# A change to a kernel

A Trainium2 kernel in Tile. Each change is traced through the code before it is run; then its result is given, and at the end why.

## The inputs

From the reference program:

~~~python
D_MODEL = 2048
BATCH = 1
SEQ = 256
DEPTH = 2
D_ATTN = D_MODEL
D_SSM = D_MODEL
D_MIX = D_ATTN + D_SSM
HEAD_DIM = 128
N_HEADS_ATTN = D_ATTN // HEAD_DIM
N_KV_GROUPS = 2
HEADS_PER_GROUP = N_HEADS_ATTN // N_KV_GROUPS
KV_WIDTH = N_KV_GROUPS * HEAD_DIM
CMP_BLOCK = 32
CMP_STRIDE = 16
CMP_RATIO = CMP_BLOCK // CMP_STRIDE
CMP_HIDDEN = 256
SLC_BLOCK = 64
N_SELECT = 16
WINDOW = 512
Q_BLOCK = 128
ROPE_THETA = 10000.0
NEG_INF = -1e30
SEL_FORCED = 1e4
SSM_HEAD_DIM = 64
N_HEADS_SSM = D_SSM // SSM_HEAD_DIM
N_SSM_GROUPS = 8
SSM_HEADS_PER_GROUP = N_HEADS_SSM // N_SSM_GROUPS
D_STATE = 128
CONV_WIDTH = 4
CONV_DIM = D_SSM + 2 * N_SSM_GROUPS * D_STATE
SSD_CHUNK = 256
PROJ_WIDTHS = (D_ATTN, KV_WIDTH, KV_WIDTH, KV_WIDTH, KV_WIDTH, KV_WIDTH, KV_WIDTH,
               3 * N_HEADS_ATTN, D_ATTN, CONV_DIM, N_HEADS_SSM, D_SSM)
D_PROJ = sum(PROJ_WIDTHS)
POS_OFFSET_MAX = 4096
kernel_name = "hymba_nsa_mamba2_hybrid"
_first_inputs = setup_inputs
~~~

The reference program's inputs, by name, type and shape:

~~~text
x: float32 [1, 256, 2048]
positions: int32 [1, 256]
norm_w: float32 [2, 2048]
w_in: float32 [2, 2048, 11856]
cmp_pe_k: float32 [2, 32, 128]
cmp_w1_k: float32 [2, 32, 128, 256]
cmp_w2_k: float32 [2, 256, 128]
cmp_pe_v: float32 [2, 32, 128]
cmp_w1_v: float32 [2, 32, 128, 256]
cmp_w2_v: float32 [2, 256, 128]
conv_w: float32 [2, 4, 4096]
conv_b: float32 [2, 4096]
dt_bias: float32 [2, 32]
a_log: float32 [2, 32]
d_skip: float32 [2, 32]
norm_attn_w: float32 [2, 2048]
norm_ssm_w: float32 [2, 2048]
w_out: float32 [2, 4096, 2048]
final_norm_w: float32 [2048]
~~~

## The kernel

This version passes the check below.

~~~python
from contextlib import ExitStack
import numpy as np
import concourse.bacc as bacc
import concourse.bass as bass
import concourse.tile as tile
from concourse import mybir
from concourse._compat import with_exitstack
from concourse.bass_utils import run_bass_kernel_spmd
F32 = mybir.dt.float32
F32R = mybir.dt.float32r
I32 = mybir.dt.int32
AF = mybir.ActivationFunctionType
OP = mybir.AluOpType
SEQ, DM, DEPTH = 256, 2048, 2
NK = DM // 128
EPS = 1e-6
NEG = -1e30
O_Q, O_KC, O_VC, O_KS, O_VS, O_KW, O_VW = 0, 2048, 2304, 2560, 2816, 3072, 3328
O_GATE, O_ZA, O_X, O_B, O_C, O_DT, O_ZS = 3584, 3632, 5680, 7728, 8752, 9776, 9808
P_NW, P_CW, P_CB, P_DS, P_NA, P_NS = 0, 16, 144, 176, 192, 208
P_PE, P_DTB, P_AL, P_FN, NP_ = 224, 288, 320, 352, 368
C_ID, C_MK, C_M2, C_CM, C_RV, C_E, C_I4, C_IF, C_SG, NC_ = 0, 128, 512, 768, 800, 801, 833, 865, 866, 867
def coltiles():
    t = [("gd", 0)]
    for g in range(8):
        t += [("C", g), ("B", g), ("x", 2 * g), ("x", 2 * g + 1), ("z", 2 * g), ("z", 2 * g + 1)]
    t += [("kc", 0), ("kc", 1), ("vc", 0), ("vc", 1)]
    t += [("ks", 0), ("kw", 0), ("ks", 1), ("kw", 1), ("q", 0), ("q", 1)]
    t += [("vs", 0), ("vw", 0), ("vs", 1), ("vw", 1)]
    for p in range(8):
        if p < 7:
            t += [("q", 2 * p + 2), ("q", 2 * p + 3)]
        t += [("za", 2 * p), ("za", 2 * p + 1)]
    return t
COL0 = {"C": O_C, "B": O_B, "x": O_X, "z": O_ZS, "kc": O_KC, "vc": O_VC, "ks": O_KS,
        "kw": O_KW, "vs": O_VS, "vw": O_VW, "q": O_Q, "za": O_ZA}
def items():
    out = []
    n = 0
    s = None
    for kind, i in coltiles():
        for hf in range(2):
            out.append(("p", kind, i, hf))
            if kind == "kc" and s is None:
                s = 0
            if s is not None:
                s += 1
                while n < 32 and s > 7 and n < (s - 7) * 32 // 13:
                    out.append(("w", n // 16, n % 16))
                    n += 1
    tail = out[-4:]
    del out[-4:]
    for half in range(2):
        for d in range(NK):
            out += [("o", d, 2 - 2 * half, half), ("o", d, 3 - 2 * half, half)]
            if half == 0 and d == 1:
                out += tail
    return out
ITEMS = items()
WITEMS = [it for it in ITEMS if it[0] != "w"]
NS = len(WITEMS)
NW1 = 32
@with_exitstack
def body(ctx: ExitStack, tc: tile.TileContext, wst, w1, xin, pos, w2, par, con, y):
    nc = tc.nc
    ACT, DVE, PE, POOL = nc.scalar, nc.vector, nc.tensor, nc.gpsimd
    NR, NH, NL, LH, LL = 5, 4, 4, 2, 2
    pp = ctx.enter_context(tc.tile_pool(name="pp", bufs=1))
    qq = ctx.enter_context(tc.tile_pool(name="qq", bufs=1, space=bass.MemoryType.PSUM))
    ctx.enter_context(tc.manual_schedule())
    cnt = [0]
    def sb(shape, tag, dt=F32, bufs=1):
        cnt[0] += 1
        return pp.tile(shape, dt, tag=tag, name=f"{tag}_{cnt[0]}", bufs=bufs)
    def pst(tag, shape=(128, 512), bufs=1):
        cnt[0] += 1
        return qq.tile(list(shape), F32, tag=tag, name=f"p{tag}_{cnt[0]}", bufs=bufs)
    def act(out, in_, f=AF.Copy, **kw):
        ACT.activation(out, in_, f, **kw)
    def tt(out, a, b, op):
        DVE.tensor_tensor(out, a, b, op=op)
    def stt(out, a, s, b, op0, op1):
        DVE.scalar_tensor_tensor(out, a, s, b, op0=op0, op1=op1)
    def f(ap):
        return ap.bitcast(F32)
    def lo(out, full, hi):
        tt(out, full, f(hi), OP.subtract)
    def mm(out, lhsT, rhs, start, stop):
        PE.matmul(out, lhsT, rhs, start=start, stop=stop, skip_group_check=True)
    def mm3(out, ah, al, bh, bl, start, stop):
        mm(out, ah, bh, start, False)
        mm(out, ah, bl, False, False)
        mm(out, al, bh, False, stop)
    raw, hi_t, lo_t = {}, {}, {}
    state = {"dma": 0, "hi": 0, "lo": 0}
    def pump_dma():
        while state["dma"] < min(state["lo"] + NR, DEPTH * NS):
            d = state["dma"]
            raw[d] = sb([128, 1024], "wr", bufs=NR)
            nc.sync.dma_start(raw[d], wst[d])
            state["dma"] += 1
    def split(i):
        while state["hi"] < min(i + LH + 1, DEPTH * NS):
            j = state["hi"]
            state["hi"] += 1
            hi_t[j] = sb([128, 1024], "wh", F32R, bufs=NH)
            act(hi_t[j], raw[j])
        while state["lo"] < min(i + LL + 1, DEPTH * NS):
            j = state["lo"]
            state["lo"] += 1
            lo_t[j] = sb([128, 1024], "wl", F32R, bufs=NL)
            lo(lo_t[j], raw[j], hi_t[j])
            pump_dma()
    xT = sb([128, NK, SEQ], "xT")
    cst = sb([128, NC_], "con")
    prm = sb([128, NP_], "par")
    attn = sb([128, NK, SEQ], "att")
    reg = attn.rearrange("p a b -> p (a b)")
    posi = sb([128, SEQ], "sin").bitcast(I32)
    nc.gpsimd.dma_start(posi, bass.AP(tensor=pos.tensor, offset=pos.offset, ap=[[0, 128], [1, SEQ]]))
    def pump_one():
        d = state["dma"]
        raw[d] = sb([128, 1024], "wr", bufs=NR)
        nc.sync.dma_start(raw[d], wst[d])
        state["dma"] += 1
    pump_one()
    nc.sync.dma_start(prm, par[0])
    for c in range(4):
        nc.sync.dma_start(xT[:, 4 * c:4 * c + 4], xin[:, 4 * c:4 * c + 4])
        if c in (0, 2):
            pump_one()
    nc.sync.dma_start(cst, con)
    pump_dma()
    ident = cst[:, C_ID:C_ID + 128]
    mk3 = cst[:, C_MK:C_MK + 384]
    ones = cst[:, C_MK + 128:C_MK + 256]
    tri = cst[:, C_MK:C_MK + 128]
    m2 = cst[:, C_M2:C_M2 + 256].rearrange("p (a b) -> p a b", a=2)
    cm = cst[:, C_CM:C_CM + 32].rearrange("p (a b) -> p a b", a=2)
    rv = cst[:, C_RV:C_RV + 1]
    i4 = cst[:, C_I4:C_I4 + 32]
    eps = sb([128, 1], "eps")
    DVE.memset(eps, EPS)
    sq = [None]
    cosT = sb([128, SEQ], "cos")
    sinT = [None]
    def rope_tables():
        for _ in range(40):
            yield
        x, r = (sb([128, 512], "Q", bufs=2) for _ in range(2))
        ang, n, r = x[:, 0:256], x[:, 256:512], r[:, 0:256]
        DVE.tensor_copy(ang, posi)
        sinT[0] = sn = sb([128, SEQ], "sin")
        yield
        DVE.tensor_scalar(ang, ang, cst[:, C_IF:C_IF + 1], None, op0=OP.mult)
        MG = 12582912.0
        DVE.tensor_scalar(n, ang, float(np.float32(1 / (2 * np.pi))), MG, op0=OP.mult, op1=OP.add)
        DVE.tensor_scalar(n, n, -MG, None, op0=OP.add)
        yield
        rest = 2 * np.pi
        parts = []
        for bits in (7, 12, 12, 24):
            e = np.floor(np.log2(abs(rest)))
            q = 2.0 ** (e - bits + 1)
            c = np.round(rest / q) * q if bits < 24 else float(np.float32(rest))
            parts.append(float(c))
            rest -= c
        src = ang
        for c in parts:
            stt(r, n, -c, src, OP.mult, OP.add)
            src = r
        PI = float(np.nextafter(np.float32(np.pi), np.float32(0)))
        DVE.tensor_scalar(r, r, PI, -PI, op0=OP.min, op1=OP.max)
        yield
        act(sn, r, AF.Sin)
        act(ang, r, AF.Sin, scale=0.5)
        yield
        tt(ang, ang, ang, OP.mult)
        DVE.tensor_scalar(cosT, ang, -2.0, 1.0, op0=OP.mult, op1=OP.add)
        DVE.tensor_scalar(sn, sn, cst[:, C_SG:C_SG + 1], None, op0=OP.mult)
    eR = sb([64, 32], "eR", F32R)
    KT = [sb([128, 2, 2, 272], f"KT{g}", F32R) for g in range(2)]
    VC = [sb([96, 128], f"VC{g}", F32R) for g in range(2)]
    PC = [None]
    for t in KT:
        POOL.memset(f(t[:, :, 0, 256:272]), 0.0)
    for t in VC:
        POOL.memset(f(t), 0.0)
    cs = sb([128, 2, 32], "cs")
    dts = sb([128, 2, 32], "dts")
    gates = sb([128, 2, 48], "gates")
    def rms(srcs, n, v, y0):
        ps = pst("t", bufs=2)
        for j, a in enumerate(srcs):
            mm(ps[:, :256], ones, a, j == 0, j == len(srcs) - 1)
        yield
        act(v, ps[:, :256], AF.Identity, scale=1.0 / n, bias=eps)
        act(y0, v, AF.Ln)
        act(y0, y0, AF.Exp, scale=-0.5)
        yield
        stt(v, v, -0.5, y0, OP.mult, OP.mult)
        tt(v, v, y0, OP.mult)
        stt(v, v, 1.5, y0, OP.add, OP.mult)
    def sumsq(x_ap, first):
        if first:
            sq[0] = sb([128, 256], "SQ")
            act(sq[0], x_ap, AF.Square)
        else:
            t = sb([128, 256], "ev")
            act(t, x_ap, AF.Square)
            POOL.tensor_tensor(sq[0], sq[0], t, op=OP.add)
    sides = []
    pending = []
    def tick():
        for s in list(sides):
            try:
                next(s)
            except StopIteration:
                sides.remove(s)
    def after(fn):
        pending.append(fn)
    rr = [None]
    def rmul(dst):
        POOL.tensor_tensor(dst, dst, rr[0], op=OP.mult)
    def evac(ps, dst, mul=True):
        t = sb([128, 256], "ev")
        act(t, ps[:, 256:512])
        tt(dst, ps[:, :256], t, OP.add)
        if mul:
            rmul(dst)
    def scaled(src, wcol, dst):
        act(dst[:, :256], src, scale=wcol)
        stt(dst[:, 256:], src, wcol, f(dst[:, :256]), OP.mult, OP.subtract)
    def rope(u, c, s):
        n = u.shape[-1]
        t = sb([128, 256], "rt")
        t = t[:, :n] if len(u.shape) == 2 else t[:, :u.shape[1] * n].rearrange("p (a b) -> p a b", b=n)
        tt(t[0:64], u[64:128], s[64:128], OP.mult)
        tt(t[64:128], u[0:64], s[0:64], OP.mult)
        tt(u, u, c, OP.mult)
        tt(u, u, t, OP.add)
    wz = sb([128, 512], "za", F32R)
    POOL.memset(f(wz), 0.0)
    pz = pst("b1")
    for _ in range(14):
        mm(pz, wz[:, 0:128], wz, True, True)
    h = [None] * NK
    split(-LH)
    for k in range(NK):
        if k == 8:
            split(1 - LH)
        h[k] = sb([128, 512], f"h{k}", F32R)
        scaled(xT[:, k], prm[:, P_NW + k:P_NW + k + 1], h[k])
    def first_sums():
        for c in (1024, 2048, 3072):
            tt(reg[:, 0:1024], reg[:, 0:1024], reg[:, c:c + 1024], OP.add)
            yield
        tt(reg[:, 0:512], reg[:, 0:512], reg[:, 512:1024], OP.add)
    sqs = [reg[:, 0:256], reg[:, 256:512]]
    for L in range(DEPTH):
        hn, sn = "hs"[L % 2], "sh"[L % 2]
        nxt = [None] * NK
        ms = [None] * NK
        V = [[None] * 2 for _ in range(2)]
        C = {}
        w1t = []
        def pump_w1(n):
            while len(w1t) < min(n, NW1):
                t = sb([128, 2, 256], "V", bufs=4)
                nc.sync.dma_start(t, w1[L * NW1 + len(w1t)])
                w1t.append(t)
        def gd_side(G):
            while not rr:
                yield
            rmul(G)
            if L == 0:
                act(eR, cst[0:64, C_E:C_E + 32])
            yield
            if L == 0:
                sides.append(rope_tables())
            yield
            ps = pst("t", bufs=2).rearrange("p (a b) -> p a b", a=4)
            for b in range(2):
                PE.transpose(ps[:, b, :], G[:, b * 128:b * 128 + 128], ident)
            yield
            x, e, z, q = (reg[:, 3584 + 64 * j:3648 + 64 * j].rearrange("p (a b) -> p a b", a=2) for j in range(4))
            ea = reg[:, 3840:3872]
            tt(x, ps[:, 0:2, 64:96], prm[:, None, P_DTB:P_DTB + 32].to_broadcast([128, 2, 32]), OP.add)
            act(gates, ps[:, 0:2, 0:48], AF.Exp, scale=-1.0)
            stt(e, x, -1.0, x, OP.mult, OP.max)
            yield
            act(e, e, AF.Exp, scale=-1.0)
            act(ea, prm[:, P_AL:P_AL + 32], AF.Exp)
            yield
            DVE.tensor_scalar(gates, gates, 1.0, None, op0=OP.add)
            DVE.reciprocal(gates, gates)
            gv = gates.rearrange("p a (h b) -> p a h b", b=3)
            DVE.tensor_scalar(gv[:, 0, :, 0], gv[:, 0, :, 0], rv, None, op0=OP.mult)
            yield
            DVE.tensor_scalar(z, e, 2.0, None, op0=OP.add)
            DVE.reciprocal(z, z)
            tt(z, z, e, OP.mult)
            tt(e, z, z, OP.mult)
            DVE.tensor_scalar(q, e, 1.0 / 15, None, op0=OP.mult)
            for k in (13, 11, 9, 7, 5, 3):
                stt(q, q, 1.0 / k, e, OP.add, OP.mult)
            stt(q, q, 1.0, z, OP.add, OP.mult)
            DVE.tensor_scalar(q, q, 2.0, None, op0=OP.mult)
            stt(dts, x, 0.0, q, OP.max, OP.add)
            stt(z, dts, -1.0, ea[:, None, :].to_broadcast([128, 2, 32]), OP.mult, OP.mult)
            yield
            yield
            ps = pst("t", bufs=2)
            mm(ps[0:32, 0:256], z[:, 0, :], mk3[:, 0:256], True, False)
            mm(ps[0:32, 128:256], z[:, 1, :], tri, False, True)
            yield
            cT = sb([128, 256], "rt")[0:32]
            cum2 = C["cum2"] = sb([96, 512], "PC", F32R)[0:64, 0:256]
            act(cum2[0:32], ps[0:32, :256])
            act(cT, ps[0:32, :256])
            yield
            lo(cum2[32:64], cT, cum2[0:32])
            ps = pst("t", bufs=2)
            for b in range(2):
                PE.transpose(ps[:, b * 32:b * 32 + 32], cT[:, b * 128:b * 128 + 128], ident[0:32, 0:32])
            yield
            DVE.tensor_copy(cs, ps[:, 0:64].rearrange("p (a b) -> p a b", a=2))
        def conv_side(U, dst, ct):
            while not rr:
                yield
            rmul(U)
            yield
            w = prm[:, P_CW + 4 * ct:P_CW + 4 * ct + 4]
            DVE.tensor_scalar(dst, U, w[:, 3:4], prm[:, P_CB + ct:P_CB + ct + 1], op0=OP.mult, op1=OP.add)
            for tap in (2, 1, 0):
                s = 3 - tap
                stt(dst[:, s:], U[:, :256 - s], w[:, tap:tap + 1], dst[:, s:], OP.mult, OP.add)
        def ssm_side(g, CV):
            yield
            act(CV, CV, AF.Silu)
            yield
            yield
            cb = pst("b1")
            Bm, Cm = CV[:, 1], CV[:, 0]
            mm(cb[:, 0:256], Bm[:, 0:128], Cm, True, True)
            mm(cb[:, 256:384], Bm[:, 128:256], Cm[:, 128:256], True, True)
            px = pst("t", bufs=2).rearrange("p (b c) -> p b c", b=2)
            for b in range(2):
                for c in range(2):
                    PE.transpose(px[:, b, c * 128:c * 128 + 128], CV[:, 2 + c, b * 128:b * 128 + 128], ident)
            yield
            pc = pst("b2", (128, 1024)).rearrange("p (h l) -> p h l", h=4)
            for hh in range(4):
                mm(pc[:, hh], eR[:, 4 * g + hh:4 * g + hh + 1].to_broadcast([64, 128]), C["cum2"], True, True)
            E = sb([128, 1536], "B", bufs=2).rearrange("p (h l) -> p h l", h=4)
            cbm = reg[:, 1536:1920]
            tt(cbm, cb[:, :384], mk3, OP.mult)
            xdt = reg[:, 2048:2560].rearrange("p (b h c) -> p b h c", b=2, h=4)
            tt(xdt, px.rearrange("p b (h c) -> p b h c", h=4),
               dts[:, :, 4 * g:4 * g + 4, None].to_broadcast([128, 2, 4, 64]), OP.mult)
            yield
            for hh in range(4):
                c = 4 * g + hh
                act(E[:, hh, 0:256], pc[:, hh], AF.Relu, scale=-1.0, bias=cs[:, 0, c:c + 1])
                act(E[:, hh, 256:384], pc[:, hh, 128:256], AF.Relu, scale=-1.0, bias=cs[:, 1, c:c + 1])
                if hh == 1:
                    yield
            yield
            act(E, E, AF.Exp, scale=-1.0)
            yield
            tt(E, E, cbm[:, None, :].to_broadcast([128, 4, 384]), OP.mult)
            yield
            yield
            py = pst("o").rearrange("p (c l) -> p c l", c=2)
            for c in range(2):
                for j in range(2):
                    mm(py[64 * j:64 * j + 64, c], xdt[:, 0, 2 * c + j], E[:, 2 * c + j, 0:256], True, False)
                for j in range(2):
                    mm(py[64 * j:64 * j + 64, c, 128:256], xdt[:, 1, 2 * c + j], E[:, 2 * c + j, 256:384],
                       False, True)
            yield
            a = reg[:, 2560:3072].rearrange("p (c l) -> p c l", c=2)
            for c in range(2):
                stt(a[:, c], CV[:, 2 + c], prm[:, P_DS + 2 * g + c:P_DS + 2 * g + c + 1], py[:, c],
                    OP.mult, OP.add)
            tt(a, a, CV[:, 4:6], OP.mult)
            yield
            s = reg[:, 3072:3584].rearrange("p (c l) -> p c l", c=2)
            act(s, a, AF.Square)
            yield
            tt(s[:, 0], s[:, 0], s[:, 1], OP.add)
            yield
            yield
            m = reg[:, 3584:4096].rearrange("p (c l) -> p c l", c=2)
            r = s[:, 1]
            yield from rms([s[:, 0]], 256, r, m[:, 1])
            yield
            for c in range(2):
                k = 2 * g + c
                stt(m[:, c], a[:, c], prm[:, P_NS + k:P_NS + k + 1], r, OP.mult, OP.mult)
            yield
            for c in range(2):
                k = 2 * g + c
                ms[k] = sb([128, 512], f"{sn}{k}", F32R)
                act(ms[k][:, :256], m[:, c])
            yield
            for c in range(2):
                k = 2 * g + c
                lo(ms[k][:, 256:], m[:, c], ms[k][:, :256])
        def build_U(u, g, kv):
            U = C["U", kv]
            pe = prm[:, P_PE + 32 * kv:P_PE + 32 * kv + 32]
            yield
            DVE.tensor_copy(U[:, 16:32, g, 15], pe[:, 16:32])
            v = u.rearrange("p (c i) -> p i c", i=16)
            for r in range(2):
                n = 16 - r
                tt(U[:, r * 16:r * 16 + 16, g, 0:n], v[:, :, r:16],
                   pe[:, r * 16:r * 16 + 16, None].to_broadcast([128, 16, n]), OP.add)
        def cmp_side(kv, acc):
            s = sb([128, 256], "uu", bufs=3)
            act(s, acc[:, :256])
            yield
            yield
            ps = pst("t", bufs=2)
            for b in range(2):
                mm(ps[:, b * 32:b * 32 + 32], s[:, b * 128:b * 128 + 128], i4, True, True)
            yield
            hd = sb([128, 2, 32], "hd")
            act(hd, ps[:, 0:64].rearrange("p (a b) -> p a b", a=2), AF.Silu)
            yield
            yield
            wc = C["w2"][:, 2 * kv:2 * kv + 2]
            ps = pst("t", bufs=2)
            if kv == 0:
                for b in range(2):
                    mm(ps[:, 0:32], wc[:, b], hd[:, b], b == 0, b == 1)
                yield
                u = sb([128, 2, 16], "cu")
                act(u, ps[:, 0:32].rearrange("p (a b) -> p a b", a=2))
                bc = [t[:, None, 31::16].to_broadcast([128, 2, 15]) for t in (cosT, sinT[0])]
                rope(u[:, :, 0:15], bc[0], bc[1])
                yield
                for g in range(2):
                    act(KT[g][:, 0, 0, 256:271], u[:, g, 0:15])
                    lo(KT[g][:, 1, 0, 256:271], u[:, g, 0:15], KT[g][:, 0, 0, 256:271])
                C["kcmp"] = 1
            else:
                for g in range(2):
                    for b in range(2):
                        mm(ps[0:16, g * 128:g * 128 + 128], hd[:, b, g * 16:g * 16 + 16], wc[:, b],
                           b == 0, b == 1)
                yield
                for g in range(2):
                    act(VC[g][0:16], ps[0:16, g * 128:g * 128 + 128])
                    act(VC[g][32:48], ps[0:16, g * 128:g * 128 + 128])
                yield
                for g in range(2):
                    lo(VC[g][64:80], ps[0:16, g * 128:g * 128 + 128], VC[g][0:16])
                C["vcmp"] = 1
        def k_side(u, g, b):
            yield
            rope(u, cosT, sinT[0])
            yield
            u = u.rearrange("p (a b) -> p a b", a=2)
            c = slice(128 * b, 128 * b + 128)
            act(KT[g][:, 0, :, c], u)
            yield
            lo(KT[g][:, 1, :, c], u, KT[g][:, 0, :, c])
        def v_side(u, g, b):
            yield
            yield
            V[g][b] = sb([128, 2, 2, 128], "V", F32R, bufs=4)
            ps = pst("t", bufs=2)
            for t in range(2):
                PE.transpose(ps[:, t * 128:t * 128 + 128], u[:, t * 128:t * 128 + 128], ident)
            yield
            p3 = ps[:, 0:256].rearrange("p (a b) -> p a b", a=2)
            act(V[g][b][:, :, 0], p3)
            yield
            lo(V[g][b][:, :, 1], p3, V[g][b][:, :, 0])
            C["nv"] = C.get("nv", 0) + 1
        def q_side(u, Q, p):
            yield
            rope(u, cosT, sinT[0])
            yield
            act(Q[:, 0], u)
            yield
            lo(Q[:, 1], u, Q[:, 0])
            if p is not None:
                sides.append(att_side(p, (C["Q", 2 * p], C["Q", 2 * p + 1])))
        SC = -float(128 ** -0.5)
        def att_side(p, Q):
            g = p // 4
            kt = KT[g]
            while "w1v" not in C:
                yield
            S = sb([128, 2, 800], "A")
            nm = sb([128, 2, 2, 3], "nm", bufs=2)
            sm = sb([128, 2, 2, 3], "sm", bufs=2)
            def scores(hh):
                s0 = pst("b1")
                for i, (a, b) in enumerate(((0, 0), (0, 1), (1, 0))):
                    mm(s0[:, :272], Q[hh][:, a, 0:128], kt[:, b, 0, :], i == 0, i == 2)
                s1 = pst("b2", (128, 1024))
                for i, (a, b) in enumerate(((0, 0), (0, 1), (1, 0))):
                    mm(s1[:, 0:272], Q[hh][:, a, 128:256], kt[:, b, 0, :], i == 0, i == 2)
                    mm(s1[:, 512:768], Q[hh][:, a, 128:256], kt[:, b, 1, 0:256], i == 0, i == 2)
                return s0, s1.rearrange("p (a b) -> p a b", a=2)
            def views(hh):
                s = S[:, hh]
                return [s[:, 0:128], s[:, 128:256], s[:, 256:272],
                        s[:, 272:528].rearrange("p (a b) -> p a b", a=2),
                        s[:, 528:784].rearrange("p (a b) -> p a b", a=2), s[:, 784:800]]
            def ttr(o, i, m, acc):
                DVE.tensor_tensor_reduce(out=o, in0=i, in1=m, op0=OP.add, op1=OP.min, scale=SC,
                                         scalar=3e38, accum_out=acc)
            def masked(hh, s0, s1):
                v = views(hh)
                ins = [(s0[:, 0:128], m2[:, 1]), (s0[:, 128:256], m2[:, 1]), (s0[:, 256:272], cm[:, 0]),
                       (s1[:, :, 0:128], m2), (s1[:, :, 128:256], m2), (s1[:, 0, 256:272], cm[:, 1])]
                for j, (i, m) in enumerate(ins):
                    ttr(v[j], i, m, nm[:, hh, j // 3, j % 3:j % 3 + 1])
            def expo(hh):
                v = views(hh)
                for j in range(6):
                    act(v[j], v[j], AF.Exp, scale=-1.0, bias=nm[:, hh, j // 3, j % 3:j % 3 + 1],
                        accum_out=sm[:, hh, j // 3, j % 3:j % 3 + 1])
            while "kcmp" not in C:
                yield
            s = scores(0)
            yield
            masked(0, *s)
            yield
            s = scores(1)
            expo(0)
            yield
            masked(1, *s)
            yield
            expo(1)
            yield
            DVE.reciprocal(sm, sm)
            gp = gates.rearrange("p a (h b) -> p h a b", b=3)[:, 2 * p:2 * p + 2]
            perm = (1, 2, 0)
            for j in range(3):
                tt(sm[:, :, :, j], sm[:, :, :, j], gp[:, :, :, perm[j]], OP.mult)
            w = S[:, :, 0:256].rearrange("p h (k c) -> p h k c", k=2)
            tt(w, w, sm[:, :, 0, 0:2, None].to_broadcast([128, 2, 2, 128]), OP.mult)
            for hh in range(2):
                for k in range(2):
                    w = S[:, hh, 272 + 256 * k:528 + 256 * k]
                    act(w, w, scale=sm[:, hh, 1, k:k + 1])
            for t, o in ((0, 256), (1, 784)):
                w = S[:, :, o:o + 16]
                tt(w, w, sm[:, :, t, 2:3].to_broadcast([128, 2, 16]), OP.mult)
            yield
            while C.get("nv", 0) < 4 or "vcmp" not in C:
                yield
            PH = sb([128, 1536], "B", F32R, bufs=2)
            PL = sb([128, 1536], "B", F32R, bufs=2)
            pts = []
            for k in range(2):
                pt = pst("t", bufs=2)
                for hh in range(2):
                    PE.transpose(pt[:, hh * 256:hh * 256 + 128], S[:, hh, 128 * k:128 * k + 128], ident)
                    PE.transpose(pt[:, hh * 256 + 128:hh * 256 + 256],
                                 S[:, hh, 272 + 256 * k:272 + 256 * k + 128], ident)
                pts.append(pt)
            yield
            for k in range(2):
                act(PH[:, 512 * k:512 * k + 512], pts[k])
            yield
            for k in range(2):
                c = slice(512 * k, 512 * k + 512)
                lo(PL[:, c], pts[k], PH[:, c])
            yield
            pt = pst("t", bufs=2)
            for k in range(2):
                for hh in range(2):
                    PE.transpose(pt[:, k * 256 + hh * 128:k * 256 + hh * 128 + 128],
                                 S[:, hh, 400 + 256 * k:528 + 256 * k], ident)
            pk = pst("t", bufs=2)
            for hh in range(2):
                for t, o in ((0, 256), (1, 784)):
                    PE.transpose(pk[0:16, hh * 256 + 128 * t:hh * 256 + 128 * t + 128],
                                 S[:, hh, o:o + 16], ident)
            yield
            c = slice(1024, 1536)
            act(PH[:, c], pt)
            pcc = PC[0]
            act(pcc[0:16], pk[0:16])
            act(pcc[64:80], pk[0:16])
            yield
            lo(PL[:, c], pt, PH[:, c])
            lo(pcc[32:48], pk[0:16], pcc[0:16])
            yield
            o = pst("o")
            for k in range(2):
                vv = V[g][k]
                c = slice(512 * k, 512 * k + 512)
                mm3(o, vv[:, 0, 0], vv[:, 0, 1], PH[:, c], PL[:, c], k == 0, False)
            mm(o, VC[g], pcc, False, False)
            o2 = o.rearrange("p (h q) -> p h q", h=2)[:, :, 128:256]
            for k in range(2):
                vv = V[g][k]
                c = slice(1024 + 256 * k, 1280 + 256 * k)
                hv = PH[:, c].rearrange("p (h q) -> p h q", h=2)
                lv = PL[:, c].rearrange("p (h q) -> p h q", h=2)
                mm3(o2, vv[:, 1, 0], vv[:, 1, 1], hv, lv, False, k == 1)
            yield
            a = reg[:, 512 * p:512 * p + 512]
            while ("zs", p) not in C:
                yield
            za = C["za", p]
            tt(a, o, za, OP.mult)
            POOL.tensor_tensor(za, a, a, op=OP.mult)
            if p == 0:
                sq[0] = sb([128, 256], "SQ")
                POOL.tensor_tensor(sq[0], za[:, 0:256], za[:, 256:512], op=OP.add)
            else:
                for j in range(2):
                    POOL.tensor_tensor(sq[0], sq[0], za[:, 256 * j:256 * j + 256], op=OP.add)
            if p == 7:
                yield
                r = sb([128, 256], "uu", bufs=3)
                yield from rms([sq[0]], DM, r, sb([128, 256], "uu", bufs=3))
                yield
                for k in range(NK + 2):
                    if k < NK:
                        stt(attn[:, k], attn[:, k], prm[:, P_NA + k:P_NA + k + 1], r, OP.mult, OP.mult)
                    if 0 < k <= NK:
                        ma[k - 1] = sb([128, 512], f"{hn}{k - 1}", F32R)
                        act(ma[k - 1][:, :256], attn[:, k - 1])
                    if k > 1:
                        lo(ma[k - 2][:, 256:], attn[:, k - 2], ma[k - 2][:, :256])
                    yield
                if L + 1 < DEPTH:
                    C["prm"] = sb([128, NP_], "par")
                    nc.gpsimd.dma_start(C["prm"], par[L + 1])
        ma = [None] * NK
        def on_coltile(kind, i, ps):
            if kind == "gd":
                G = sb([128, 512], "za")[:, 0:256]
                evac(ps, G, False)
                sides.append(gd_side(G))
            elif kind in ("C", "B", "x"):
                g = i // 2 if kind == "x" else i
                if kind == "C":
                    if g % 2:
                        t = reg[:, 0:1536]
                    else:
                        t = sb([128, 1600], "A")[:, 0:1536]
                    C["CV"] = t.rearrange("p (a b) -> p a b", a=6)
                U = sb([128, 256], "uu", bufs=3)
                evac(ps, U, False)
                ct = {"C": 24 + i, "B": 16 + i, "x": i}[kind]
                s = {"C": 0, "B": 1, "x": 2 + i % 2}[kind]
                sides.append(conv_side(U, C["CV"][:, s], ct))
            elif kind == "z":
                evac(ps, C["CV"][:, 4 + i % 2])
                if i % 2:
                    sides.append(ssm_side(i // 2, C["CV"]))
            elif kind in ("kc", "vc"):
                if i == 0 and kind == "kc":
                    C["w2"] = sb([128, 4, 128], "za")
                    nc.gpsimd.dma_start(C["w2"], w2[L])
                    pump_w1(4)
                    for j, X in ((1, sb([128, 1600], "A")), (0, sb([128, 1536], "B", bufs=2))):
                        C["U", j] = X[:, 0:1024].rearrange("p (r g n) -> p r g n", r=32, g=2)
                u = sb([128, 256], "uu", bufs=3)
                evac(ps, u)
                sides.append(build_U(u, i, int(kind == "vc")))
            elif kind in ("ks", "kw", "vs", "vw"):
                u = sb([128, 256], "uu", bufs=3)
                evac(ps, u)
                sides.append((k_side if kind[0] == "k" else v_side)(u, i, int(kind[1] == "w")))
            elif kind == "q":
                if i == 0:
                    PC[0] = sb([96, 512], "PC", F32R)
                    POOL.memset(f(PC[0]), 0.0)
                u = sb([128, 256], "uu", bufs=3)
                evac(ps, u)
                C["Q", i] = sb([128, 2, 256], "Q", F32R, bufs=2)
                sides.append(q_side(u, C["Q", i], i // 2 if i % 2 else None))
            elif kind == "za":
                if i % 2 == 0:
                    C["za", i // 2] = sb([128, 512], "za")
                z = C["za", i // 2]
                evac(ps, z[:, 256 * (i % 2):256 * (i % 2) + 256])
                if i % 2:
                    def zs(z=z, p=i // 2):
                        yield
                        act(z, z, AF.Silu)
                        C["zs", p] = 1
                    sides.append(zs())
        slot = -1
        for it in ITEMS:
            if it[0] == "w":
                kv, j = it[1], it[2]
                if j == 0:
                    C["acc"] = pst("b2", (128, 1024)) if kv == 0 else pst("o")
                acc = C["acc"]
                U = C["U", kv].rearrange("p r g n -> p r (g n)")
                rw = w1t[16 * kv + j]
                for m in range(2):
                    q = 2 * (j % 2) + m
                    mm(acc[32 * q:32 * q + 32, 0:256], U[:, 2 * j + m], rw[:, m], j < 2, j > 13)
                pump_w1(16 * kv + j + 5)
                if j == 15:
                    sides.append(cmp_side(kv, acc))
                    if kv:
                        C["w1v"] = 1
                continue
            slot += 1
            i = L * NS + slot
            if it[0] == "p":
                first, last = it[3] == 0, it[3] == 1
                src = h[8 * it[3]:8 * it[3] + 8]
            else:
                d, kq = it[1:3]
                first, last = kq % 2 == 0, kq % 2 == 1
                src = ms[8 * kq - 16:8 * kq - 8] if kq >= 2 else ma[8 * kq:8 * kq + 8]
            if first:
                ps = pst("pj", bufs=2)
            wh = hi_t[i].rearrange("p (k c) -> p k c", k=8)
            wl = lo_t[i].rearrange("p (k c) -> p k c", k=8)
            for k in range(8):
                mm(ps, wh[:, k], src[k], first and k == 0, False)
                mm(ps[:, 0:256], wl[:, k], src[k][:, 0:256], False, last and k == 7)
            split(i)
            if slot == 0:
                rr[:] = []
                rt_ = sb([128, 256], "rr")
                rgen = rms(sqs, DM, rt_, sb([128, 256], "uu", bufs=3))
            if L == 0 and slot < 2:
                for c in (2 * slot, 2 * slot + 1):
                    act(reg[:, 1024 * c:1024 * c + 1024], xT[:, 4 * c:4 * c + 4].rearrange("p a b -> p (a b)"),
                        AF.Square)
                if slot:
                    sides.append(first_sums())
            if slot == (0 if L else 6):
                next(rgen)
            if slot == (1 if L else 7):
                for _ in rgen:
                    pass
                rr.append(rt_)
            todo, pending[:] = list(pending), []
            for fn in todo:
                fn()
            tick()
            if last:
                if it[0] == "p":
                    after(lambda kind=it[1], j=it[2], ps=ps: on_coltile(kind, j, ps))
                else:
                    def fin(d=it[1], half=it[3], ps=ps):
                        tt(xT[:, d], xT[:, d], ps[:, 0:256], OP.add)
                        tt(xT[:, d], xT[:, d], ps[:, 256:512], OP.add)
                        if not half:
                            return
                        if d < NK - 1:
                            sumsq(xT[:, d], d == 0)
                        else:
                            t = sb([128, 256], "ev")
                            act(t, xT[:, d], AF.Square)
                            C["sqs"] = [sq[0], t]
                        if L + 1 < DEPTH:
                            nxt[d] = sb([128, 512], f"{sn}{d}", F32R)
                            scaled(xT[:, d], C["prm"][:, P_NW + d:P_NW + d + 1], nxt[d])
                        else:
                            act(xT[:, d], xT[:, d], scale=prm[:, P_FN + d:P_FN + d + 1])
                    after(fin)
        for fn in pending:
            fn()
        pending[:] = []
        while sides:
            tick()
        h, sqs = nxt, C["sqs"]
        if L + 1 < DEPTH:
            prm = C["prm"]
    r = sb([128, 256], "rr")
    for _ in rms(sqs, DM, r, sb([128, 256], "uu", bufs=3)):
        pass
    for c in range(8):
        eng = POOL if c in (2, 5) else DVE
        x2 = xT[:, 2 * c:2 * c + 2]
        eng.tensor_tensor(x2, x2, r[:, None, :].to_broadcast([128, 2, 256]), op=OP.mult)
        nc.sync.dma_start(y[:, 2 * c:2 * c + 2], x2)
def constants():
    c = np.zeros((128, NC_), np.float32)
    i = np.arange(128)
    tri = (i[:, None] <= i[None, :]).astype(np.float32)
    c[:, C_ID:C_ID + 128] = np.eye(128)
    c[:, C_MK:C_MK + 128] = tri
    c[:, C_MK + 128:C_MK + 256] = 1.0
    c[:, C_MK + 256:C_MK + 384] = tri
    c[:, C_M2 + 128:C_M2 + 256] = np.where(i[None, :] <= i[:, None], 0.0, NEG)
    for b in range(2):
        t = i + 128 * b
        n = np.arange(16)
        ok = (16 * n[None, :] + 31 <= t[:, None]) & (n[None, :] < 15)
        c[:, C_CM + 16 * b:C_CM + 16 * b + 16] = np.where(ok, 0.0, NEG)
    c[:, C_RV] = i >= 31
    for r in range(64):
        c[r, C_E + r % 32] = 1.0
    for r in range(128):
        c[r, C_I4 + r % 32] = 1.0
    c[:, C_IF] = np.tile((10000.0 ** (-np.arange(64, dtype=np.float64) / 64)).astype(np.float32), 2)
    c[:, C_SG] = np.where(i < 64, 1.0, -1.0)
    return c
def pack_weights(w_in, w_out):
    out = np.empty((DEPTH * NS, 128, 1024), np.float32)
    for l in range(DEPTH):
        wi = w_in[l].reshape(2, 8, 128, -1)
        wo = w_out[l].reshape(4, 8, 128, -1)
        for n, it in enumerate(WITEMS):
            d3 = out[l * NS + n].reshape(128, 8, 128)
            if it[0] == "p":
                kind, i, hf = it[1:]
                if kind == "gd":
                    d3[:] = 0.0
                    d3[:, :, 0:48] = wi[hf][:, :, O_GATE:O_GATE + 48].transpose(1, 0, 2)
                    d3[:, :, 64:96] = wi[hf][:, :, O_DT:O_DT + 32].transpose(1, 0, 2)
                else:
                    c = COL0[kind] + 128 * i
                    d3[:] = wi[hf][:, :, c:c + 128].transpose(1, 0, 2)
            else:
                d, kq = it[1], it[2]
                d3[:] = wo[kq][:, :, 128 * d:128 * d + 128].transpose(1, 0, 2)
    return out
def pack_w1(w1k, w1v):
    w = np.stack([w1k, w1v], 1).reshape(DEPTH * NW1, 2, 128, 256)
    return np.ascontiguousarray(w.transpose(0, 2, 1, 3))
def cols(v):
    return v.reshape(-1, 128).T
def pack_params(norm_w, pe_k, pe_v, conv_w, conv_b, dt_bias, a_log, d_skip,
                norm_attn_w, norm_ssm_w, final_norm_w):
    p = np.zeros((DEPTH, 128, NP_), np.float32)
    for l in range(DEPTH):
        q = p[l]
        q[:, P_NW:P_NW + 16] = cols(norm_w[l])
        q[:, P_CW:P_CW + 128] = conv_w[l].reshape(4, 32, 128).transpose(2, 1, 0).reshape(128, 128)
        q[:, P_CB:P_CB + 32] = cols(conv_b[l])
        q[:, P_DS:P_DS + 16] = cols(np.repeat(d_skip[l], 64))
        q[:, P_NA:P_NA + 16] = cols(norm_attn_w[l])
        q[:, P_NS:P_NS + 16] = cols(norm_ssm_w[l])
        q[:, P_PE:P_PE + 32] = pe_k[l].T
        q[:, P_PE + 32:P_PE + 64] = pe_v[l].T
        q[:, P_DTB:P_DTB + 32] = dt_bias[l][None, :]
        q[:, P_AL:P_AL + 32] = a_log[l][None, :]
        q[:, P_FN:P_FN + 16] = cols(final_norm_w)
    return p
def layout(x, positions, norm_w, w_in, cmp_pe_k, cmp_w1_k, cmp_w2_k, cmp_pe_v, cmp_w1_v, cmp_w2_v,
           conv_w, conv_b, dt_bias, a_log, d_skip, norm_attn_w, norm_ssm_w, w_out, final_norm_w):
    A = lambda v: np.asarray(v)
    return [
        pack_weights(A(w_in), A(w_out)),
        pack_w1(A(cmp_w1_k), A(cmp_w1_v)),
        np.ascontiguousarray(A(x)[0].T.reshape(NK, 128, SEQ).transpose(1, 0, 2)),
        np.ascontiguousarray(A(positions)[0]),
        np.ascontiguousarray(np.stack([A(cmp_w2_k), A(cmp_w2_v)], 1).reshape(DEPTH, 4, 128, 128).transpose(0, 2, 1, 3)),
        pack_params(A(norm_w), A(cmp_pe_k), A(cmp_pe_v), A(conv_w), A(conv_b),
                    A(dt_bias), A(a_log), A(d_skip), A(norm_attn_w), A(norm_ssm_w), A(final_norm_w)),
        constants(),
    ]
_NAMES = ("wst", "w1", "xin", "pos", "w2", "par", "con")
def kernel(**inputs):
    arrays = layout(**inputs)
    nc = bacc.Bacc("TRN2", target_bir_lowering=False, num_devices=1)
    aps = [nc.dram_tensor(n, a.shape, mybir.dt.from_np(a.dtype), kind="ExternalInput").ap()
           for n, a in zip(_NAMES, arrays)]
    y = nc.dram_tensor("y", (128, NK, SEQ), F32, kind="ExternalOutput").ap()
    with tile.TileContext(nc) as tc:
        body(tc, *aps, y)
    if not nc.is_finalized():
        nc.finalize()
    r = run_bass_kernel_spmd(nc, [dict(zip(_NAMES, arrays))], core_ids=[0])
    out = np.asarray(r.results[0]["y"])
    return np.ascontiguousarray(out.transpose(2, 1, 0).reshape(1, SEQ, DM))
~~~

## The check

Each version is built for the chip and then run in the instruction-level simulator with its race detector on. The run must end, and the outputs must be finite and agree with the reference within bounds. A version can fail by a data race, a semaphore race, a deadlock, NaN or inf, wrong values, a read of memory that it has not written, or a refusal by the build. The simulator fills memory that was never written with NaN and refuses most reads of bytes that still belong to an earlier tile. Tile gives a tile its slot at its first write; tiles of one tag take their slots in the order in which the code first writes them, while other ready work may be reordered; a deadlock over slots is found when the kernel is built.

## Change 1, to the kernel above

~~~diff
--- before.py
+++ after.py
@@ -38,7 +38,9 @@
     out = []
     n = 0
     s = None
-    for kind, i in coltiles():
+    tiles = coltiles()
+    out += [("p",) + t + (hf,) for hf in range(2) for t in tiles[:2]]
+    for kind, i in tiles[2:]:
         for hf in range(2):
             out.append(("p", kind, i, hf))
             if kind == "kc" and s is None:
@@ -64,6 +66,7 @@
 def body(ctx: ExitStack, tc: tile.TileContext, wst, w1, xin, pos, w2, par, con, y):
     nc = tc.nc
     ACT, DVE, PE, POOL = nc.scalar, nc.vector, nc.tensor, nc.gpsimd
+    RS, RA = 5, 1
     NR, NH, NL, LH, LL = 5, 4, 4, 2, 2
     pp = ctx.enter_context(tc.tile_pool(name="pp", bufs=1))
     qq = ctx.enter_context(tc.tile_pool(name="qq", bufs=1, space=bass.MemoryType.PSUM))
@@ -99,17 +102,19 @@
             raw[d] = sb([128, 1024], "wr", bufs=NR)
             nc.sync.dma_start(raw[d], wst[d])
             state["dma"] += 1
-    def split(i):
+    def split(i, part=1024):
         while state["hi"] < min(i + LH + 1, DEPTH * NS):
             j = state["hi"]
             state["hi"] += 1
             hi_t[j] = sb([128, 1024], "wh", F32R, bufs=NH)
-            act(hi_t[j], raw[j])
+            for c in range(0, 1024, part):
+                act(hi_t[j][:, c:c + part], raw[j][:, c:c + part])
         while state["lo"] < min(i + LL + 1, DEPTH * NS):
             j = state["lo"]
             state["lo"] += 1
             lo_t[j] = sb([128, 1024], "wl", F32R, bufs=NL)
-            lo(lo_t[j], raw[j], hi_t[j])
+            for c in range(0, 1024, part):
+                lo(lo_t[j][:, c:c + part], raw[j][:, c:c + part], hi_t[j][:, c:c + part])
             pump_dma()
     xT = sb([128, NK, SEQ], "xT")
     cst = sb([128, NC_], "con")
@@ -117,18 +122,23 @@
     attn = sb([128, NK, SEQ], "att")
     reg = attn.rearrange("p a b -> p (a b)")
     posi = sb([128, SEQ], "sin").bitcast(I32)
-    nc.gpsimd.dma_start(posi, bass.AP(tensor=pos.tensor, offset=pos.offset, ap=[[0, 128], [1, SEQ]]))
     def pump_one():
         d = state["dma"]
         raw[d] = sb([128, 1024], "wr", bufs=NR)
         nc.sync.dma_start(raw[d], wst[d])
         state["dma"] += 1
+    def load_x(a, b):
+        nc.sync.dma_start(xT[:, a:b], xin[:, a:b])
     pump_one()
     nc.sync.dma_start(prm, par[0])
-    for c in range(4):
-        nc.sync.dma_start(xT[:, 4 * c:4 * c + 4], xin[:, 4 * c:4 * c + 4])
-        if c in (0, 2):
-            pump_one()
+    load_x(0, 4)
+    load_x(4, 8)
+    pump_one()
+    load_x(8, 12)
+    pump_one()
+    load_x(12, 16)
+    pump_one()
+    pump_one()
     nc.sync.dma_start(cst, con)
     pump_dma()
     ident = cst[:, C_ID:C_ID + 128]
@@ -141,6 +151,7 @@
     i4 = cst[:, C_I4:C_I4 + 32]
     eps = sb([128, 1], "eps")
     DVE.memset(eps, EPS)
+    lnw = sb([128, 1], "lnw")
     sq = [None]
     cosT = sb([128, SEQ], "cos")
     sinT = [None]
@@ -247,15 +258,17 @@
     h = [None] * NK
     split(-LH)
     for k in range(NK):
-        if k == 8:
-            split(1 - LH)
+        if k in (8, 12):
+            split(k // 4 - 1 - LH, 512)
         h[k] = sb([128, 512], f"h{k}", F32R)
         scaled(xT[:, k], prm[:, P_NW + k:P_NW + k + 1], h[k])
-    def first_sums():
-        for c in (1024, 2048, 3072):
-            tt(reg[:, 0:1024], reg[:, 0:1024], reg[:, c:c + 1024], OP.add)
-            yield
-        tt(reg[:, 0:512], reg[:, 0:512], reg[:, 512:1024], OP.add)
+    xf = xT.rearrange("p a b -> p (a b)")
+    for c in (0, 1024, 2048):
+        POOL.tensor_tensor(reg[:, c:c + 1024], xf[:, c:c + 1024], xf[:, c:c + 1024], op=OP.mult)
+        if c == 1024:
+            POOL.tensor_tensor(reg[:, 0:1024], reg[:, 0:1024], reg[:, 1024:2048], op=OP.add)
+    split(3 - LH, 512)
+    nc.gpsimd.dma_start(posi, bass.AP(tensor=pos.tensor, offset=pos.offset, ap=[[0, 128], [1, SEQ]]))
     sqs = [reg[:, 0:256], reg[:, 256:512]]
     for L in range(DEPTH):
         hn, sn = "hs"[L % 2], "sh"[L % 2]
@@ -302,8 +315,10 @@
             tt(z, z, e, OP.mult)
             tt(e, z, z, OP.mult)
             DVE.tensor_scalar(q, e, 1.0 / 15, None, op0=OP.mult)
+            yield
             for k in (13, 11, 9, 7, 5, 3):
                 stt(q, q, 1.0 / k, e, OP.add, OP.mult)
+            yield
             stt(q, q, 1.0, z, OP.add, OP.mult)
             DVE.tensor_scalar(q, q, 2.0, None, op0=OP.mult)
             stt(dts, x, 0.0, q, OP.max, OP.add)
@@ -325,11 +340,15 @@
                 PE.transpose(ps[:, b * 32:b * 32 + 32], cT[:, b * 128:b * 128 + 128], ident[0:32, 0:32])
             yield
             DVE.tensor_copy(cs, ps[:, 0:64].rearrange("p (a b) -> p a b", a=2))
+            C["gd"] = 1
         def conv_side(U, dst, ct):
             while not rr:
                 yield
             rmul(U)
             yield
+            while C.get("conv") == slot:
+                yield
+            C["conv"] = slot
             w = prm[:, P_CW + 4 * ct:P_CW + 4 * ct + 4]
             DVE.tensor_scalar(dst, U, w[:, 3:4], prm[:, P_CB + ct:P_CB + ct + 1], op0=OP.mult, op1=OP.add)
             for tap in (2, 1, 0):
@@ -349,6 +368,8 @@
                 for c in range(2):
                     PE.transpose(px[:, b, c * 128:c * 128 + 128], CV[:, 2 + c, b * 128:b * 128 + 128], ident)
             yield
+            while "gd" not in C:
+                yield
             pc = pst("b2", (128, 1024)).rearrange("p (h l) -> p h l", h=4)
             for hh in range(4):
                 mm(pc[:, hh], eR[:, 4 * g + hh:4 * g + hh + 1].to_broadcast([64, 128]), C["cum2"], True, True)
@@ -694,6 +715,7 @@
                         C["zs", p] = 1
                     sides.append(zs())
         slot = -1
+        acc_of = {}
         for it in ITEMS:
             if it[0] == "w":
                 kv, j = it[1], it[2]
@@ -721,26 +743,36 @@
                 first, last = kq % 2 == 0, kq % 2 == 1
                 src = ms[8 * kq - 16:8 * kq - 8] if kq >= 2 else ma[8 * kq:8 * kq + 8]
             if first:
-                ps = pst("pj", bufs=2)
+                acc_of[it[1:3] if it[0] == "p" else d] = pst("o") if slot == 1 else pst("pj", bufs=2)
+            ps = acc_of[it[1:3] if it[0] == "p" else d]
             wh = hi_t[i].rearrange("p (k c) -> p k c", k=8)
             wl = lo_t[i].rearrange("p (k c) -> p k c", k=8)
             for k in range(8):
                 mm(ps, wh[:, k], src[k], first and k == 0, False)
                 mm(ps[:, 0:256], wl[:, k], src[k][:, 0:256], False, last and k == 7)
+            if slot == 3:
+                for fn in pending:
+                    fn()
+                pending[:] = []
             split(i)
             if slot == 0:
                 rr[:] = []
                 rt_ = sb([128, 256], "rr")
                 rgen = rms(sqs, DM, rt_, sb([128, 256], "uu", bufs=3))
-            if L == 0 and slot < 2:
-                for c in (2 * slot, 2 * slot + 1):
-                    act(reg[:, 1024 * c:1024 * c + 1024], xT[:, 4 * c:4 * c + 4].rearrange("p a b -> p (a b)"),
-                        AF.Square)
-                if slot:
-                    sides.append(first_sums())
-            if slot == (0 if L else 6):
+            if L == 0 and slot == 0:
+                split(2)
+                act(reg[:, 3072:4096], xf[:, 3072:4096], AF.Square)
+            if L == 0 and slot == 1:
+                tt(reg[:, 2048:3072], reg[:, 2048:3072], reg[:, 3072:4096], OP.add)
+            if L == 0 and slot == 3:
+                act(lnw, eps, AF.Ln)
+                tt(reg[:, 0:1024], reg[:, 0:1024], reg[:, 2048:3072], OP.add)
+                tt(reg[:, 0:512], reg[:, 0:512], reg[:, 512:1024], OP.add)
+            if slot == (0 if L else RS):
                 next(rgen)
-            if slot == (1 if L else 7):
+            if slot == (1 if L else RS + RA):
+                next(rgen)
+            if slot == (1 if L else RS + RA + 1):
                 for _ in rgen:
                     pass
                 rr.append(rt_)
~~~

### Trace

1. The hunks in order.
- `items()`: the first four items become gd/0, C0/0, gd/1, C0/1.
- `RS, RA = 5, 1`: the rms steps of layer 0.
- `split(i, part)`: column pieces of "wh"/"wl" tiles.
- Prologue DMAs: `posi` moves later, five `pump_one`.
- `lnw`: new tag, one float per partition.
- `h` loop: `split` at k = 8 and 12. POOL squares go into `reg`, then `split(3 - LH, 512)` and the `posi` DMA.
- `gd_side`: two more yields, `C["gd"]`. `conv_side`: one start per slot. `ssm_side`: waits for "gd".
- Main loop: `acc_of`, slot 1 in PSUM tag "o", early pending at slot 3, regrouped sums, three rms steps.

2. Do the weights still match the items? `WITEMS` is filtered from `ITEMS`, and `pack_weights` enumerates `WITEMS`, so block n is the block that slot n multiplies. `s` and `n` start only at "kc", so the "w" items do not move. `tail = out[-4:]` is untouched. Halves select `h[8 * it[3]:8 * it[3] + 8]`: slots 0, 1 read h[0:8], slots 2, 3 read h[8:16]. The four blocks remain consistent.

3. Accumulators. Slot 0: key ("gd",0) gets "pj". Slot 1: ("C",0) gets "o". Slots 2 and 3 have `first` false and look these up. The lambda binds `ps=ps`. The "o" items use key `d`; each d has its kq pair adjacent, and the second half overwrites the key at `first`. The tail "p" items have tuple keys. Two groups are open at once, each with its own start flag. The Trainium skill's PSUM page says a `first_mm` clears bits of one 2 KiB bank; a [128,512] fp32 tile fills one bank and the two tiles have different tags, so neither clears the other. Banks: pj 2, t 2, b1 1, b2 2, o 1 = 8, as before.

4. Release of those banks. gd finishes at slot 2 and goes into `pending`; slot 3 runs it after its matmuls, so `evac` reads it there. Slot 4 (B0) takes the second pj, slot 6 (x0) the one gd left at slot 3, slot 8 B0's, evacuated in slot 6. C0 in "o" is evacuated in slot 4; the next "o" is `py` many slots later. In layer 1 slot 1 also takes "o"; its last holder, att p = 7, was read by `tt(a, o, za, OP.mult)` before that layer ended. No wait points forward.

5. Weight ring, by hand: NH = NL = 4, NR = 5. Five `pump_one` make dma = 5; `pump_dma` then adds none. `split(-2)`: hi < 1, j = 0, and raw[5] is queued. k = 8: `split(2 - 1 - 2)` = split(-1), j = 1. k = 12: split(0), j = 2. Then `split(1)`: j = 3. Four slots full, dma = 9. At slot 0, `split(0)` does nothing and the added `split(2)` has hi < 5: j = 4, which needs block 0's slot. Its matmuls were just issued for slot 0, so ACT and DVE wait on earlier PE work only. Slots 1 and 2 add none; slot 3, `split(3)`: j = 5, needs block 1, whose matmuls were at slot 1. Steady state: j = i + 2 needs block i - 2. raw[j+5] waits for both readers of raw[j], issued before `pump_dma`. Can PE slot 0 depend on later ACT work? It needs h[0:8] and block 0, all issued before. Closed.

6. Pieces: with part = 512 both loops cover 0..511 and 512..1023; with 1024 one pass. Every byte is written before a matmul.

7. Sum of squares. POOL writes reg 0:1024, 1024:2048, adds the second into the first, then writes 2048:3072. ACT writes 3072:4096 at slot 0. Slot 1 DVE adds it into 2048:3072; slot 3 adds that into 0:1024, then 512:1024 into 0:512. All 16 column blocks land in `sqs` once. Reader: `next(rgen)` at slot 5. POOL operands are SBUF fp32, which GPSIMD may access. The GPSIMD page warns about one Pool instruction reading partitions another core wrote; here each core reads its own partitions elementwise. The tracked reads by DVE carry Tile's dependencies.

8. `rms` yields twice. Layer 0: slot 5 matmuls, slot 6 acts, slot 7 the rest and `rr.append`. Layer 1: slot 0 matmuls; slot 1 `next` then the `for`. The first `mul` evacuation is z0, at slot 12. Good.

9. Tag "uu", 3 slots: first writes are U_C (slot 4), y0 (slot 6, before `todo`), U_B (slot 6), then U_x0 in slot 8. Does U_x0 find a slot, since U_C's conv runs only in tick 8, after the evacuation? y0's last reads are the `stt` of slot 7, so one slot is free. A strict rotation would hand out U_C's, but the older order U_C, U_B, y0, U_x0 would have asked for the same one at the same place; the pool gives free slots. U_B's conv now comes at tick 9, and U_x1 is written in slot 10, after U_C and U_B are both free.

10. Can the conv gate spin? `slot` is the enclosing loop variable, bound before any side runs. Tick 8: C; tick 9: B; tick 10: x0; tick 11: x1. Later tiles arrive every two slots. None remains for the `while sides` drain, where `slot` would stand still. The Silu over CV is at tick 15, after z1 in slot 14: all six parts written.

11. gd chain: rmul tick 7, transposes 9, dts 15, cumsum matmul 17, cum2 acts 18, `lo` and transposes 19, `cs` and "gd" 20. ssm(0) starts tick 14, reaches `cb`/`px` at 17. Without the gate it would read `C["cum2"]` at 18; the gate holds it to 20, where `gd_side` is earlier in `sides`. While held, `px` keeps one "t" slot; the cumsum tile holds the other, read by ACT at 18, and the tick 19 transposes take it. `px` is read by `tt(xdt, ...)` at 20. No cycle. In layer 1 "gd" is set at tick 16, ahead.

12. Two slots of delay in ssm(0): `py` tick 26, `a` 27, last `lo` 36. ssm(1) writes xdt at 30, `a` at 37, `m` past 40. The "A" tile of group 2 is first written at tick 29, after CV's reads at 27. gd's scratch at reg 3584.. is dead before `m`. Ordering holds on each queue.

13. `posi`: same DMA, still before `tensor_copy(ang, posi)`, some 40 ticks after tick 8; the "sin" slot passes to `sn` only after that read. `lnw` reads `eps`, memset earlier; Ln(1e-6) is finite and unread.

14. Space, padded to 32 bytes, per partition: xT, att 32768; con 3488; par 1472; sin, cos, SQ, ev, rt, rr 6144; wr, wh, wl 53248; Q 4096; eR 128; KT 8704; VC 1024; cs, dts, gates 896; za, PC 4096; h and s tags 65536; V 8192; uu 3072; B 12288; A 6400; nm, sm, hd, cu 640; eps 32. Total 212224; `lnw` makes 212256, below about 212,800 (about 208 KiB).

15. Nothing stayed open. The riskiest new access is ssm(0)'s read of `cum2` and `cs`, closed by `while "gd" not in C`; next is block 4's early slot, closed by `split(2)` standing after slot 0's matmuls. The forecast is a pass, with slot allocation under the manual schedule the remaining doubt.

Verdict before the run: it passes the check (chance of passing: 88 in 100).

### Result

The version passed the check.

## Why change 1 passed

A near version read memory that it had not written, or went out of bounds:

~~~text
RuntimeError: Attempt to read data for sbuf tensor PC_138_735 (id: 127) accessed memory that's partially uninitialized
~~~

From that version to this one:

~~~diff
--- before.py
+++ after.py
@@ -341,4 +341,5 @@
             yield
             DVE.tensor_copy(cs, ps[:, 0:64].rearrange("p (a b) -> p a b", a=2))
+            C["gd"] = 1
         def conv_side(U, dst, ct):
             while not rr:
@@ -368,4 +369,6 @@
                     PE.transpose(px[:, b, c * 128:c * 128 + 128], CV[:, 2 + c, b * 128:b * 128 + 128], ident)
             yield
+            while "gd" not in C:
+                yield
             pc = pst("b2", (128, 1024)).rearrange("p (h l) -> p h l", h=4)
             for hh in range(4):
~~~

`ssm_side` for group 0 reads tiles that `gd_side` writes, and the change delays the writer. The two added yields around `for k in (13, 11, 9, 7, 5, 3):` move layer 0's `act(cum2[0:32], ps[0:32, :256])` to tick 18, `lo(cum2[32:64], cT, cum2[0:32])` to tick 19 and the copy into `cs` to tick 20. The first `ssm_side` is appended in slot 14 and, unheld, would issue its `mm(pc[:, hh], ...)` at tick 18. At that point rows 0 to 31 of `C["cum2"]` are written and rows 32 to 63 are not.

The near version's message fits: a tile of tag "PC" is "partially uninitialized". The message names only the tile, but the code leaves that `mm` as the reader: `lo` reads only rows 0 to 31 of `cum2`, already written, and the other "PC" tile, `PC[0]`, is memset whole. The lines that differ are `C["gd"] = 1` after the copy into `cs`, and `while "gd" not in C:` before `pc`. They hold the matmul to tick 20, after both halves in program order, so Tile records the dependence. They also cover `cs`, which the Relu biases would read at tick 19, before its write at 20.

In the kernel before the change the same lines ran two ticks earlier: `lo` at 17, `cs` at 18, with `gd_side` ahead in `sides`. That order protected them without a flag. The rule, that a read needs an earlier write, comes from the check and the message.

The trace in hindsight. Step 11 decided it: it put the cum2 acts at tick 18, `lo` at 19 and "gd" at 20, and said that without the gate the read would fall at 18. The near version's message agrees with that.

The ring count in step 5 (`split(2)` at slot 0 makes block 4), the delayed ticks 26, 27 and 36 in step 12, and the 212256 bytes of step 14 recount the same.

Step 9 leans on "the pool gives free slots", the builder's slot choice, which the printed code does not show. The pass settles for this build that the "uu" order and the early block 4 do not deadlock and that the space fits. A chip run of either version is not run.

To carry over. When yields are added to one of several generators stepped by a common tick, recount the tick of each of its writes against the first reader in the other generators, and check that the last write comes before that reader in program order, by the ticks or because a flag set after the last write holds that reader back.
